# A change to a kernel

A Trainium2 kernel in Tile for eight cores. Each change is traced through the code before it is run; then its result is given, and at the end why.

## The inputs

From the reference program:

~~~python
D_MODEL = 1024
BATCH = 1
SEQ = 2048
DEPTH = 1
D_MIX = D_MODEL
D_A = D_MIX // 4
D_B = D_MIX // 4
D_C = D_MIX // 2
A_HEADS = 4
A_HEAD_DIM = D_A // A_HEADS
SGU_CHUNK = 128
CONV_WIDTH = 31
C_HEADS = 4
C_HEAD_DIM = D_C // C_HEADS
HGRN_CHUNK = 64
LN_EPS = 1e-5
DEEPNORM_ALPHA = (2 * DEPTH) ** 0.25
DEEPNORM_BETA = (8 * DEPTH) ** -0.25
SPLIT_SIZES = (D_A, D_A, D_A, D_B, D_B, D_B, D_C, D_C, D_C, D_C)
D_IN = 3 * D_A + 3 * D_B + 4 * D_C
kernel_name = "hybrid_sgu_conformer_hgrn2_deepnorm"
_first_inputs = setup_float32
_narrow_inputs = setup_float32
~~~

The reference program's inputs, by name, type and shape, before any split over the cores:

~~~text
x: bfloat16 [1, 2048, 1024]
w_in: bfloat16 [1, 1024, 3584]
sgu_ln_g: bfloat16 [1, 256]
sgu_ln_b: bfloat16 [1, 256]
sgu_w: bfloat16 [1, 4, 128, 128]
sgu_b: bfloat16 [1, 4, 128]
conv_w: bfloat16 [1, 31, 256]
conv_b: bfloat16 [1, 256]
conv_ln_g: bfloat16 [1, 256]
conv_ln_b: bfloat16 [1, 256]
hgrn_lb: bfloat16 [1, 512]
hgrn_norm_g: bfloat16 [1, 512]
w_out: bfloat16 [1, 1024, 1024]
post_ln_g: bfloat16 [1, 1024]
post_ln_b: bfloat16 [1, 1024]
~~~

## The kernel

This version passes the check below. Lines that stand in the diff are not repeated here, as marked.

~~~python
import ml_dtypes
import numpy as np
import concourse.bass as bass
import concourse.tile as tile
from concourse import mybir
from concourse.libnrt import PhysicalAddress, get_dma_mask_from_physical
from concourse.replica_groups import logical_to_physical_core_id
F32 = mybir.dt.float32
BF = mybir.dt.bfloat16
U8 = mybir.dt.uint8
AF = mybir.ActivationFunctionType
ALU = mybir.AluOpType
ET = mybir.EngineType
ALPHA = 2.0 ** 0.25
# ... lines 15 to 22 stand in the diff
    eye = np.eye(128, dtype=np.float32)
    m32 = np.zeros((128, 32), np.float32)
    m32[np.arange(128), np.arange(128) % 32] = 1.0
    f = np.concatenate([eye, np.triu(np.ones((128, 128), np.float32)), m32], axis=1).astype(ml_dtypes.bfloat16)
    m = np.zeros((128, len(LEVELS), 64), np.uint8)
    for li, h in enumerate(LEVELS):
        ts = [t for t in range(128) if (t // h) % 2 == 1]
        for j, t in enumerate(ts):
            lo = (t // (2 * h)) * 2 * h
            m[lo:lo + h, li, j] = 1
    mb = m.reshape(128, -1).view(ml_dtypes.bfloat16)
    return np.ascontiguousarray(np.concatenate([f, mb], axis=1))
def _route_to_rank0(arm, rank):
    base = arm.logical - arm.logical % 8
    dst = logical_to_physical_core_id(base, arm.node_id_4)
    src = logical_to_physical_core_id(base + rank, arm.node_id_4)
    return dst, get_dma_mask_from_physical(src, dst)
def kernel(tc, ins, outs):
    nc = tc.nc
    out = outs[0]
    x, w_in, w_out = ins["x"], ins["w_in"], ins["w_out"]
    v, s, g, te = nc.vector, nc.scalar, nc.gpsimd, nc.tensor
    NCST = 288 + len(LEVELS) * 32
    const_d = nc.inline_tensor(_consts(), name="const_c")
    with (
        tc.tile_pool(name="cst", bufs=1) as cst,
        tc.tile_pool(name="wts", bufs=1) as wts,
        tc.tile_pool(name="act", bufs=1) as act,
        tc.tile_pool(name="lvl", bufs=2) as lvl,
        tc.tile_pool(name="mp", bufs=3) as mp,
        tc.tile_pool(name="dr", bufs=1, space=bass.MemoryType.DRAM) as dr,
        tc.tile_pool(name="pj", bufs=2, space=bass.MemoryType.PSUM) as pj,
        tc.tile_pool(name="ps", bufs=2, space=bass.MemoryType.PSUM) as ps,
        tc.tile_pool(name="pz", bufs=1, space=bass.MemoryType.PSUM) as pz,
    ):
        kon = cst.tile([128, NCST], BF, name="kon")
# ... lines 59 to 64 stand in the diff
        xn = act.tile([128, 2, 1024], BF, name="xn")
        xh = act.tile([32, 1024], BF, name="xh")
        v.memset(xh[:].bitcast(F32), 0.0)
        cwr = cst.tile([64, 128], BF, name="cwr")
        v.memset(cwr[:].bitcast(F32), 0.0)
        vec = cst.tile([10, 128], BF, name="vec")
        for gi in range(8):
            na = 4 if gi < 7 else 3
            if gi % 2 == 0:
                eng = g
            else:
                eng = nc.scalar
            eng.dma_start(out=cwr[8 * gi:8 * gi + 8, 0:32 * na].rearrange("b (a c) -> b a c", c=32),
                          in_=ins["conv_w"][0, 4 * gi:4 * gi + na, :].rearrange("a (b c) -> b a c", c=32))
        g.dma_start(out=vec[0:2, :], in_=ins["conv_b"].rearrange("o (c p) -> (o c) p", p=128))
        g.dma_start(out=vec[2:4, :], in_=ins["conv_ln_g"].rearrange("o (c p) -> (o c) p", p=128))
        g.dma_start(out=vec[4:6, :], in_=ins["conv_ln_b"].rearrange("o (c p) -> (o c) p", p=128))
        g.dma_start(out=vec[6:10, :], in_=ins["hgrn_norm_g"].rearrange("o (c p) -> (o c) p", p=128))
        pid = nc.sync.partition_id()
        xrows = x.rearrange("b s d -> (b s) d")
# ... lines 85 to 92 stand in the diff
            for i in range(parts):
                eng.dma_start(out=t[:, :, i * m:(i + 1) * m], in_=win[:, :, lo + i * m:lo + (i + 1) * m])
            wg[name] = t
        one_n = cst.tile([128, 128], BF, name="one_n")
        v.memset(one_n[:], 1.0 / 128)
        one_c = cst.tile([128, 128], BF, name="one_c")
# ... lines 99 to 105 stand in the diff
        hb = act.tile([128, 2, 292], BF, name="hb")
        v.memset(hb[:, :, 288:292].bitcast(F32), 0.0)
        pre_s = act.tile([128, 8, 64], BF, name="pre_s")
        v.memset(pre_s[:, 0, :].bitcast(F32), 0.0)
        suf = act.tile([128, 4, 256], F32, name="suf")
        g.memset(suf[:], 1.0)
        xT = act.tile([128, 8, 288], BF, name="xT")
        fT = act.tile([128, 4, 256], F32, name="fT")
        pre = act.tile([128, 4, 256], BF, name="pre")
        kT = act.tile([128, 4, 256], BF, name="kT")
        qT = act.tile([128, 4, 256], BF, name="qT")
        kk = act.tile([128, 4, 256], BF, name="kk")
        qq = act.tile([128, 4, 256], BF, name="qq")
        V = act.tile([128, 2, 512], BF, name="V")
        P = act.tile([128, 8, 128], BF, name="P")
        P01 = act.tile([128, 4, 128], BF, name="P01")
        msg = act.tile([128, 8, 66], BF, name="msg")
        got = act.tile([128, 8, 66], BF, name="got")
        run = act.tile([128, 7, 64], F32, name="run")
        Sb = act.tile([128, 8, 64], BF, name="Sb")
        sg = act.tile([128, 2, 288], BF, name="sg")
        yT = act.tile([128, 8, 256], BF, name="yT")
        agT = act.tile([128, 2, 256], BF, name="agT")
        bgT = act.tile([128, 2, 256], BF, name="bgT")
        cgT = act.tile([128, 4, 256], BF, name="cgT")
        hs = act.tile([128, 8, 286], BF, name="hs")
        vg = act.tile([128, 2, 256], BF, name="vg")
        vn = act.tile([128, 2, 256], BF, name="vn")
        uT = act.tile([128, 2, 256], BF, name="uT")
        wT = cst.tile([128, 4, 128], BF, name="wT")
        vT = cst.tile([128, 10], F32, name="vT")
        vga = cst.tile([128, 4], F32, name="vga")
        cb = act.tile([128, 2, 256], BF, name="cb")
        cen = act.tile([128, 2, 256], BF, name="cen")
        every = [wts.tile([128, 8, 1024], BF, name=f"every{t}") for t in range(2)]
        own = pid == 0
        orow = out.rearrange("b (r t p) d -> p (b r) t d", r=8, t=2)
        hdr = dr.tile([256, 292], BF, name="hdr")
        def projT(name, b0, nb, off=32, n=256, pool=None, tag="pj"):
            p = (pool or pj).tile([128, nb, n], F32, tag=tag, name="p_" + name)
            for b in range(nb):
                for k in range(8):
                    te.matmul(p[:, b, :], lhsT=wg[name][:, k, (b0 + b) * 128:(b0 + b + 1) * 128],
                              rhs=xT[:, k, off:off + n], start=(k == 0), stop=(k == 7))
            return p
        def projN(name, t, lo, n):
            p = pj.tile([128, n], F32, tag="pj", name="pn_" + name)
            for k in range(8):
# ... lines 154 to 178 stand in the diff
                def f_half(hp, p):
                    h2 = slice(hp * 2, hp * 2 + 2)
                    s.activation(out=fT[:, h2, :], in_=p[:], func=AF.Sigmoid)
                    s.activation(out=kT[:, h2, :], in_=p[:], func=AF.Sigmoid, scale=-1.0)
                    s.activation(out=pre[:, h2, :], in_=p[:], func=AF.Sigmoid)
                    for hd in range(hp * 2, hp * 2 + 2):
                        v.tensor_tensor_scan(out=sfx[:, hd, 0:256][:, ::-1], data0=fT[:, hd, ::-1], data1=ones[:],
                                             initial=1.0, op0=ALU.mult, op1=ALU.mult)
                    v.tensor_tensor(out=kk[:, h2, :], in0=kT[:, h2, :], in1=sfx[:, h2, 1:257], op=ALU.mult)
                p = f_proj(0)
                f_half(0, p)
                p1 = f_proj(1)
                pw = ps.tile([128, 64], BF, tag="ps", name="p_cw")
                te.transpose(pw[:], cwr[:], ident[0:64, 0:64])
                cwT = cst.tile([128, 64], BF, name="cwT")
                v.tensor_scalar(out=cwT[:], in0=pw[:], scalar1=0.5, scalar2=None, op0=ALU.mult)
                wst = cst.tile([128, 64, 32], BF, name="wst")
                g.tensor_tensor(out=wst[:], in0=m32.unsqueeze(1).broadcast_to([128, 64, 32]),
                                in1=cwT[:].unsqueeze(2).broadcast_to([128, 64, 32]), op=ALU.mult)
                f_half(1, p1)
                s.preload_act_table_set("silu_and_others")
                p = ps.tile([128, 8, 32], BF, tag="ps", name="p_xt")
                for k in range(8):
                    te.transpose(p[:, k, :], xh[:, k * 128:(k + 1) * 128], ident[0:32, 0:32])
                v.tensor_copy(out=xT[:, :, 0:32], in_=p[:])
                for l in range(1, 8):
                    tl = act.tile([128, 4, 256 >> l], F32 if l == 7 else BF, name=f"T{l}")
                    pv_ = T[1 << (l - 1)][:].rearrange("p h (b two) -> p h b two", two=2)
                    v.tensor_tensor(out=tl[:], in0=pv_[:, :, :, 0], in1=pv_[:, :, :, 1], op=ALU.mult)
                    T[1 << l] = tl
                for u in range(2):
                    v.tensor_copy(out=msg[:, u::2, 64:66].bitcast(F32), in_=sfx[:, :, 0:1])
                for hp in range(2):
                    p = projT("cq", hp * 2, 2)
                    s.activation(out=qT[:, hp * 2:hp * 2 + 2, :], in_=p[:], func=AF.Silu)
                Ms, pend = {}, {}
                def views(h):
                    return lambda ap: ap[:].rearrange("p n (b two h) -> p n b two h", two=2, h=h)
                def up(h):
                    bv, nb = views(h), 128 // h
                    M = mp.tile([128, 4, 256], BF, name="M")
                    Ms[h] = M
                    Mv, prev, sufv, qv, kv = bv(M), bv(pre), bv(suf), bv(qT), bv(kT)
                    if h == 1:
                        g.tensor_copy(out=Mv[:, :, :, 0, :], in_=kv[:, :, :, 0, :])
                        g.tensor_copy(out=sufv[:, :, :, 0, :], in_=prev[:, :, :, 1, :])
                    else:
                        g.tensor_tensor(out=Mv[:, :, :, 0, :], in0=kv[:, :, :, 0, :], in1=sufv[:, :, :, 0, :], op=ALU.mult)
                    v.tensor_tensor(out=Mv[:, :, :, 1, :], in0=qv[:, :, :, 1, :], in1=prev[:, :, :, 1, :], op=ALU.mult)
                    if h < 128:
                        Tv = T[h][:].rearrange("p n (b two) -> p n b two", two=2)
                        if h > 1:
                            g.tensor_tensor(out=sufv[:, :, :, 0, :], in0=sufv[:, :, :, 0, :],
                                            in1=Tv[:, :, :, 1].unsqueeze(3).broadcast_to([128, 4, nb, h]), op=ALU.mult)
                        v.tensor_tensor(out=prev[:, :, :, 1, :], in0=prev[:, :, :, 1, :],
                                        in1=Tv[:, :, :, 0].unsqueeze(3).broadcast_to([128, 4, nb, h]), op=ALU.mult)
                    else:
                        v.tensor_tensor(out=qq[:, :, 0:128], in0=qT[:, :, 0:128], in1=pre[:, :, 0:128], op=ALU.mult)
                def gram(h):
                    M = Ms[h]
                    if h < 32:
                        pm = ps.tile([128, 8, 64], F32, tag="ps", name="p_m")
                        for t in range(2):
                            for hd in range(4):
                                r = M[:, hd, t * 128:(t + 1) * 128].rearrange("p (b two h) -> p b two h", two=2, h=h)[:, :, 1, :]
                                te.matmul(pm[:, t * 4 + hd, :], lhsT=M[:, hd, t * 128:(t + 1) * 128], rhs=r, start=True, stop=True)
                    elif h < 128:
                        pm = ps.tile([128, 8, 64], F32, tag="ps", name="p_m")
                        for b in range(64 // h):
                            lo = 2 * h * b
                            for t in range(2):
                                for hd in range(4):
                                    te.matmul(pm[lo:lo + h, t * 4 + hd, 0:h], lhsT=M[:, hd, t * 128 + lo:t * 128 + lo + h],
                                              rhs=M[:, hd, t * 128 + lo + h:t * 128 + lo + 2 * h], start=True, stop=True, tile_position=(0, lo))
                    else:
                        pm = ps.tile([128, 4, 128], F32, tag="ps", name="p_m2")
                        for hd in range(4):
                            te.matmul(pm[:, hd, :], lhsT=M[:, hd, 0:128], rhs=M[:, hd, 128:256], start=True, stop=True)
                    pend[h] = pm
                def merge(h):
                    pm = pend[h]
                    if h < 32:
                        Pv = P[:].rearrange("p n (b two h) -> p n b two h", two=2, h=h)[:, :, :, 1, :]
                        mk = maskt[:, LEVELS.index(h), :].rearrange("p (b h) -> p b h", h=h).unsqueeze(1).broadcast_to([128, 8, 64 // h, h])
                        v.copy_predicated(out=Pv, mask=mk, data=pm[:].rearrange("p n (b h) -> p n b h", h=h))
                    elif h < 128:
                        for b in range(64 // h):
                            lo = 2 * h * b
                            s.copy(out=P[lo:lo + h, :, lo + h:lo + 2 * h], in_=pm[lo:lo + h, :, 0:h])
                    else:
                        s.copy(out=P01[:], in_=pm[:])
                        for hd in range(4):
                            s.activation(out=qq[:, hd, 128:256], in_=Ms[128][:, hd, 128:256], func=AF.Copy, scale=T[128][:, hd, 0:1])
                def diag(t):
                    pd = ps.tile([128, 4, 128], F32, tag="ps", name="p_d")
                    for h in range(4):
                        te.matmul(pd[:, h, :], lhsT=kT[:, h, t * 128:(t + 1) * 128], rhs=qT[:, h, t * 128:(t + 1) * 128], start=True, stop=True)
                    v.tensor_tensor(out=P[:, t * 4:t * 4 + 4, :], in0=pd[:], in1=ident.unsqueeze(1).broadcast_to([128, 4, 128]), op=ALU.mult)
                sgp = []
                def glu(c):
                    p = projT("bv", 2 + c, 1, off=0, n=288)
                    s.activation(out=sg[:, c, :], in_=p[:, 0, :], func=AF.Tanh, scale=0.5)
                def val(c):
                    sgp.append(projT("bv", c, 1, off=0, n=288, pool=pz, tag=f"z0{c}"))
                def hmul(c):
                    v.scalar_tensor_tensor(out=hb[:, c, 0:288], in0=sg[:, c, :], scalar=1.0, in1=sgp[c][:, 0, :], op0=ALU.add, op1=ALU.mult)
                def ci(t):
                    p = projN("ci", t, 0, 512)
                    s.copy(out=V[:, t, :], in_=p[:])
                def vgate(t):
                    p = projN("auv", t, 256, 256)
                    s.activation(out=vg[:, t, :], in_=p[:], func=AF.Gelu_apprx_tanh)
                glu(0)
                up(1)
                diag(0)
                diag(1)
                glu(1)
                gram(1)
                up(2)
                merge(1)
                val(0)
                gram(2)
                up(4)
                merge(2)
                val(1)
                hmul(0)
                gram(4)
                up(8)
                hmul(1)
                merge(4)
                load_w("bg", 1280, 256)
                nc.sync.dma_start(out=hdr[:].rearrange("(c p) t -> p c t", p=128), in_=hb[:])
                sw = cst.tile([128, 4, 128], BF, name="sw")
                nc.sync.dma_start(out=sw[:], in_=ins["sgu_w"].rearrange("o h t s -> t (o h) s"))
                lng = cst.tile([128, 256], BF, name="lng")
                lnb = cst.tile([128, 256], BF, name="lnb")
                nc.sync.dma_start(out=lng[:], in_=ins["sgu_ln_g"].broadcast_to([128, 256]))
                nc.sync.dma_start(out=lnb[:], in_=ins["sgu_ln_b"].broadcast_to([128, 256]))
                for a in range(4):
                    nc.sync.dma_start(out=hs[32 * a:32 * a + 32, :, :], in_=hdr[:].rearrange("(b c) t -> c b t", c=32)[:, :, a:a + 286])
                bsb = cst.tile([128, 2, 128], BF, name="bsb")
                for h in range(4):
                    nc.sync.dma_start(out=bsb[64 * (h % 2):64 * (h % 2) + 64, h // 2, :],
                                      in_=ins["sgu_b"][0, h:h + 1, :].broadcast_to([64, 128]))
                ci(0)
                pk = pz.tile([128, 8, 128], BF, tag="z10", name="p_k")
                for hd in range(4):
                    for t in range(2):
                        te.transpose(pk[:, hd * 2 + t, :], kk[:, hd, t * 128:(t + 1) * 128], ident)
                kn = act.tile([128, 8, 128], BF, name="kn")
                s.copy(out=kn[:, 0:4, :], in_=pk[:, 0:4, :])
                s.copy(out=kn[:, 4:8, :], in_=pk[:, 4:8, :])
                gram(8)
                up(16)
                merge(8)
                ci(1)
                s.preload_act_table_set("gelu_apprx_tanh_and_others")
                gram(16)
                up(32)
                merge(16)
                vgate(0)
                pS = pz.tile([128, 4, 128], F32, tag="z11", name="p_S")
                for hd in range(4):
                    for t in range(2):
                        te.matmul(pS[:, hd, :], lhsT=kn[:, hd * 2 + t, :], rhs=V[:, t, hd * 128:(hd + 1) * 128], start=(t == 0), stop=(t == 1))
                s.copy(out=msg[:, :, 0:64], in_=pS[:].rearrange("p h (u v) -> p (h u) v", u=2))
                gram(32)
                merge(32)
                up(64)
                inc = cc.remote_dma_broadcast_einops(got[:], msg[:], remote_sem=cc.sems[0], rearrange="R P S F -> S P R F")
                cc.wait_inc(cc.sems[0], inc, acquire=[got[:]])
# ... lines 350 to 356 stand in the diff
                up(128)
                pv = pz.tile([128, 10], BF, tag="z10", name="p_v")
                te.transpose(pv[:], vec[:], ident[0:10, 0:10])
                v.tensor_copy(out=vT[:], in_=pv[:])
                v.tensor_scalar(out=vga[:], in0=vT[:, 6:10], scalar1=1.0 / ALPHA, scalar2=None, op0=ALU.mult)
                p = projT("auv", 0, 2)
                s.activation(out=uT[:], in_=p[:], func=AF.Gelu_apprx_tanh)
                s.preload_act_table_set("silu_and_others")
                gram(128)
                merge(128)
                mva = act.tile([128, 2, 2], F32, name="mva")
                for t in range(2):
                    st = act.tile([128, 6], F32, name=f"st{t}")
# ... lines 370 to 376 stand in the diff
                                           in1=got[:, j, 0:64], op0=ALU.mult, op1=ALU.add)
# ... lines 378 to 383 stand in the diff
                g.dma_start(out=pg[:], in_=ins["post_ln_g"].broadcast_to([128, 1024]))
                g.dma_start(out=pb[:], in_=ins["post_ln_b"].broadcast_to([128, 1024]))
                for t in range(2):
                    v.tensor_scalar(out=vn[:, t, :], in0=vg[:, t, :], scalar1=mva[:, t, 0:1], scalar2=mva[:, t, 1:2], op0=ALU.subtract, op1=ALU.mult)
                v.tensor_tensor(out=vn[:], in0=vn[:], in1=lng[:].unsqueeze(1).broadcast_to([128, 2, 256]), op=ALU.mult)
                v.tensor_tensor(out=vn[:], in0=vn[:], in1=lnb[:].unsqueeze(1).broadcast_to([128, 2, 256]), op=ALU.add)
                v.tensor_scalar(out=bsb[:], in0=bsb[:], scalar1=1.0 / ALPHA, scalar2=None, op0=ALU.mult)
                pc = pz.tile([128, 2, 256], F32, tag="z11", name="p_c")
                for c in range(2):
                    for gi in range(8):
                        for i in range(4):
                            cb_ = c * 4 + i
                            te.matmul(pc[32 * i:32 * i + 32, c, :], lhsT=wst[:, gi * 8 + cb_, :], rhs=hs[:, cb_, 2 + 4 * gi:258 + 4 * gi],
                                      start=(gi == 0), stop=(gi == 7), tile_position=(0, 32 * i))
                for c in range(2):
                    s.activation(out=cb[:, c, :], in_=pc[:, c, :], func=AF.Identity, bias=vT[:, c:c + 1])
                pw = pz.tile([128, 4, 128], BF, tag="z10", name="p_w")
# ... lines 401 to 450 stand in the diff
                        vs = slice(hd * 128, (hd + 1) * 128)
                        te.matmul(p[:, hd, :], lhsT=V[:, 0, vs], rhs=(P01 if t else P)[:, hd, :], start=True, stop=False, skip_group_check=True)
                        if t:
# ... lines 454 to 481 stand in the diff
                                      start=(first and k == ks[0]), stop=(last and k == ks[-1]), skip_group_check=True)
                        if first:
# ... lines 484 to 547 stand in the diff
~~~

## The check

Each version is built for the chip and then run in the instruction-level simulator with its race detector on. The run must end, and the outputs must be finite and agree with the reference within bounds. A version can fail by a data race, a semaphore race, a deadlock, NaN or inf, wrong values, a read of memory that it has not written, or a refusal by the build. The simulator fills memory that was never written with NaN and refuses most reads of bytes that still belong to an earlier tile. Tile gives a tile its slot at its first write; tiles of one tag take their slots in the order in which the code first writes them, while other ready work may be reordered; a deadlock over slots is found when the kernel is built. The race detector takes semaphore waits and drains, with what follows from them, as order. Queue order serves between TensorE's matmuls and transposes, except in the row-tile case below; on another engine it does not order a compute instruction's write after an earlier compute instruction's read, whatever the distance. It also counts as data races, when nothing orders them, two engines on one PSUM bank and 32-partition quadrant, reads included; two matmuls from different row tiles of one tiling mode into one bank and quadrant; and two Pool instructions in which different Q7 cores both read or both write the same 16 partitions, the cores being counted from each operand's start partition. A wait on an engine's compute instruction covers its earlier compute instructions. Most reads of SBUF or PSUM bytes last written under another tensor's name are refused, padding included.

## Change 1, to the kernel above

~~~diff
--- before.py
+++ after.py
@@ -15,8 +15,7 @@
 EPS = 1e-5
 GROUPS = [list(range(8))]
 LEVELS = [1, 2, 4, 8, 16]
-SEND_GROUPS = [[1, 4, 5], [2, 3, 6, 7]]
-SLOT = {r: r for r in range(8)}
+SEND_GROUPS = [[1], [4, 5], [2, 3, 6, 7]]
 def input_shard_spec():
     return {}
 def _consts():
@@ -59,6 +58,10 @@
         nc.scalar.dma_start(out=kon[:], in_=const_d[:, :])
         ident, caus, m32 = kon[:, 0:128], kon[:, 128:256], kon[:, 256:288]
         maskt = kon[:, 288:NCST].bitcast(U8).rearrange("p (l j) -> p l j", j=64)
+        wg = {}
+        win = w_in.rearrange("o (k p) e -> p (o k) e", p=128)
+        wg["cf"] = wts.tile([128, 8, 512], BF, name="w_cf")
+        nc.scalar.dma_start(out=wg["cf"][:, 0:4, 0:256], in_=win[:, 0:4, 2048:2304])
         s.preload_act_table_set("sigmoid_and_others")
         ones = cst.tile([128, 256], BF, name="ones")
         v.memset(ones[:], 1.0)
@@ -85,8 +88,6 @@
         nc.sync.dma_start(out=xn[:, 0, :], in_=xrows[bass.ds(pid * 256, 128), :])
         nc.sync.dma_start(out=xn[:, 1, :], in_=xrows[bass.ds(pid * 256 + 128, 128), :])
         hoff = nc.sync.snap((pid + 7) % 8)
-        wg = {}
-        win = w_in.rearrange("o (k p) e -> p (o k) e", p=128)
         def load_w(name, lo, n=512, parts=1, eng=nc.sync):
             t = wts.tile([128, 8, n], BF, name="w_" + name)
             m = n // parts
@@ -99,7 +100,7 @@
         v.memset(one_c[:], 1.0 / 256)
         epsc = cst.tile([128, 1], F32, name="epsc")
         v.memset(epsc[:], EPS)
-        mhalf = cst.tile([128, 2], F32, name="mhalf")
+        mhalf = cst.tile([128, 4], F32, name="mhalf")
         v.memset(mhalf[:], -0.5)
         sfx = act.tile([128, 4, 258], F32, name="sfx")
         v.memset(sfx[:, :, 256:258], 1.0)
@@ -154,25 +155,26 @@
                 te.matmul(p[:], lhsT=xT[:, k, 32 + t * 128:160 + t * 128], rhs=wg[name][:, k, lo:lo + n],
                           start=(k == 0), stop=(k == 7))
             return p
-        with tc.collective(replica_groups=GROUPS, shared_outs=[got[:], Sb[:]] + [e[:, 1:8, :] for e in every], sems=8) as cc:
+        with tc.collective(replica_groups=GROUPS, shared_outs=[got[:], Sb[:]] + [e[:, 1:8, :] for e in every], sems=11) as cc:
             with tc.manual_schedule():
                 warm = pj.tile([128, 256], F32, tag="pj", name="p_warm")
                 for _ in range(14):
                     te.matmul(warm[:], lhsT=ones[:, 0:128], rhs=ones[:], start=True, stop=True)
-                load_w("cf", 2048, parts=2)
+                nc.sync.dma_start(out=wg["cf"][:, 4:8, 0:256], in_=win[:, 4:8, 2048:2304])
+                nc.sync.dma_start(out=wg["cf"][:, :, 256:512], in_=win[:, :, 2304:2560])
                 nc.sync.dma_start(out=xh[:, :], in_=xrows[bass.ds(hoff * 256 + 224, 32), :], cond=(pid > 0))
                 load_w("cq", 1536, parts=2)
                 load_w("bv", 768, parts=2)
                 load_w("ci", 2560)
                 load_w("auv", 0)
                 load_w("ag", 512, 256)
-                for t in range(2):
-                    for half in range(2):
+                for half in range(2):
+                    for t in range(2):
                         p = pj.tile([128, 4, 128], BF, tag="pj", name="p_xt")
                         for k in range(4):
                             kx = half * 4 + k
                             te.transpose(p[:, k, :], xn[:, t, kx * 128:(kx + 1) * 128], ident)
-                        v.tensor_copy(out=xT[:, half * 4:half * 4 + 4, 32 + t * 128:160 + t * 128], in_=p[:])
+                        (s.copy if t else v.tensor_copy)(out=xT[:, half * 4:half * 4 + 4, 32 + t * 128:160 + t * 128], in_=p[:])
                 T = {1: fT}
                 def f_proj(hp):
                     return projT("cf", hp * 2, 2)
@@ -350,7 +352,6 @@
                 load_w("cg", 3072, eng=g)
                 wo = wts.tile([128, 8, 1024], BF, name="wo")
                 wor = w_out.rearrange("o (k p) e -> p (o k) e", p=128)
-                g.dma_start(out=wo[:, 0:4, :], in_=wor[:, 0:4, :])
                 vgate(1)
                 gram(64)
                 merge(64)
@@ -370,7 +371,7 @@
                     v.bn_stats(out=st[:], in_=vg[:, t, :])
                     v.bn_aggr(out=mva[:, t, :], in_=st[:])
                 v.tensor_scalar(out=mva[:, :, 1], in0=mva[:, :, 1], scalar1=EPS, scalar2=None, op0=ALU.add)
-                g.tensor_tensor(out=mva[:, :, 1], in0=mva[:, :, 1], in1=mhalf[:], op=ALU.pow)
+                g.tensor_tensor(out=mva[:, :, 1], in0=mva[:, :, 1], in1=mhalf[:, 0:2], op=ALU.pow)
                 v.tensor_copy(out=run[:, 0, :], in_=got[:, 0, 0:64])
                 for j in range(1, 7):
                     v.scalar_tensor_tensor(out=run[:, j, :], in0=run[:, j - 1, :], scalar=got[:, j, 64:66].bitcast(F32),
@@ -378,6 +379,7 @@
                 v.tensor_copy(out=pre_s[:, 1:8, :], in_=run[:])
                 inc = cc.remote_dma_broadcast_einops(Sb[:], pre_s[:], remote_sem=cc.sems[1], rearrange="R P S F -> S P R F")
                 cc.wait_inc(cc.sems[1], inc, acquire=[Sb[:]])
+                g.dma_start(out=wo[:, 0:4, :], in_=wor[:, 0:4, :])
                 g.dma_start(out=wo[:, 4:8, :], in_=wor[:, 4:8, :])
                 pg = cst.tile([128, 1024], BF, name="pg")
                 pb = cst.tile([128, 1024], BF, name="pb")
@@ -401,50 +403,33 @@
                 for h in range(4):
                     te.transpose(pw[:, h, :], sw[:, h, :], ident)
                 v.scalar_tensor_tensor(out=wT[:], in0=pw[:], scalar=1.0 / ALPHA, in1=caus.unsqueeze(1).broadcast_to([128, 4, 128]), op0=ALU.mult, op1=ALU.mult)
-                pag = projT("ag", 0, 2)
-                s.activation(out=agT[:], in_=pag[:], func=AF.Silu)
-                g.tensor_tensor(out=agT[:], in0=agT[:], in1=uT[:], op=ALU.mult)
-                pm = pz.tile([128, 256], F32, tag="z00", name="p_mean")
-                for c in range(2):
-                    te.matmul(pm[:], lhsT=one_c[:], rhs=cb[:, c, :], start=(c == 0), stop=(c == 1))
-                v.tensor_tensor(out=cen[:], in0=cb[:], in1=pm[:].unsqueeze(1).broadcast_to([128, 2, 256]), op=ALU.subtract)
-                csq = act.tile([128, 2, 256], BF, name="csq")
-                s.activation(out=csq[:], in_=cen[:], func=AF.Square)
-                p = projT("bg", 0, 2)
-                s.activation(out=bgT[:], in_=p[:], func=AF.Silu)
-                pvr = pz.tile([128, 2], F32, tag="z01", name="p_var")
-                for t in range(2):
-                    for c in range(2):
-                        te.matmul(pvr[:, t:t + 1], lhsT=csq[:, c, t * 128:(t + 1) * 128], rhs=one_c[:, 0:1], start=(c == 0), stop=(c == 1))
-                bve = act.tile([128, 2], F32, name="bve")
-                brs = act.tile([128, 2], BF, name="brs")
-                v.tensor_scalar(out=bve[:], in0=pvr[:], scalar1=EPS, scalar2=None, op0=ALU.add)
-                g.tensor_tensor(out=brs[:], in0=bve[:], in1=mhalf[:], op=ALU.pow)
-                pms = []
-                for pr in range(2):
-                    pm = ps.tile([128, 2, 128], F32, tag="ps", name="p_mx")
-                    for t in range(2):
+                def gate(name, t, dst):
+                    nb = wg[name].shape[2] // 128
+                    p = pj.tile([128, nb, 128], F32, tag="pj", name=f"p_{name}{t}")
+                    for b in range(nb):
+                        for k in range(8):
+                            te.matmul(p[:, b, :], lhsT=wg[name][:, k, b * 128:(b + 1) * 128],
+                                      rhs=xT[:, k, 32 + t * 128:160 + t * 128], start=(k == 0), stop=(k == 7))
+                    s.activation(out=dst[:, :, t * 128:(t + 1) * 128], in_=p[:], func=AF.Silu)
+                def a_gate(t):
+                    cs = slice(t * 128, (t + 1) * 128)
+                    gate("ag", t, agT)
+                    g.tensor_tensor(out=agT[:, :, cs], in0=agT[:, :, cs], in1=uT[:, :, cs], op=ALU.mult)
+                pmx = {}
+                def sgu_mm(t):
+                    pm = pz.tile([128, 2, 128], F32, tag=f"z{1 - t}0", name="p_mx")
+                    for pr in range(2):
                         for hh in range(2):
                             hd = pr * 2 + hh
-                            te.matmul(pm[64 * hh:64 * hh + 64, t, :], lhsT=vn[:, t, hd * 64:(hd + 1) * 64], rhs=wT[:, hd, :], start=True, stop=True)
-                    pms.append(pm)
-                for pr in range(2):
+                            te.matmul(pm[64 * hh:64 * hh + 64, pr, :], lhsT=vn[:, t, hd * 64:(hd + 1) * 64], rhs=wT[:, hd, :], start=True, stop=True)
+                    pmx[t] = pm
+                def y_a(t):
+                    cs = slice(t * 128, (t + 1) * 128)
                     tmp = lvl.tile([128, 2, 128], BF, name="tmpa")
-                    v.tensor_tensor(out=tmp[:], in0=pms[pr][:], in1=bsb[:, pr, :].unsqueeze(1).broadcast_to([128, 2, 128]), op=ALU.add)
-                    v.tensor_tensor(out=yT[:, pr, :], in0=tmp[:].rearrange("p t c -> p (t c)"), in1=agT[:, pr, :], op=ALU.mult)
-                def cgate(hp):
-                    p = projT("cg", hp * 2, 2)
-                    s.activation(out=cgT[:, hp * 2:hp * 2 + 2, :], in_=p[:], func=AF.Silu)
-                cgate(0)
-                prb = pz.tile([128, 256], F32, tag="z10", name="p_rb")
-                for t in range(2):
-                    te.matmul(prb[:, t * 128:(t + 1) * 128], lhsT=brs[:, t:t + 1].broadcast_to([128, 128]), rhs=ident, start=True, stop=True)
-                v.tensor_tensor(out=cen[:], in0=cen[:], in1=prb[:].unsqueeze(1).broadcast_to([128, 2, 256]), op=ALU.mult)
-                for c in range(2):
-                    s.activation(out=cb[:, c, :], in_=cen[:, c, :], func=AF.Silu, scale=vT[:, 2 + c:3 + c], bias=vT[:, 4 + c:5 + c])
-                v.scalar_tensor_tensor(out=yT[:, 2:4, :], in0=bgT[:], scalar=1.0 / ALPHA, in1=cb[:], op0=ALU.mult, op1=ALU.mult)
+                    v.tensor_tensor(out=tmp[:], in0=pmx[t][:], in1=bsb[:], op=ALU.add)
+                    v.tensor_tensor(out=yT[:, 0:2, cs], in0=tmp[:], in1=agT[:, :, cs], op=ALU.mult)
                 Sv = Sb[:].rearrange("p (h u) v -> p h (u v)", u=2)
-                po, zp = {}, {}
+                po, osq, og, rsb, zp = {}, {}, {}, {}, {}
                 def o_mm(t):
                     p = ps.tile([128, 4, 128], F32, tag="ps", name="p_o")
                     for hd in range(4):
@@ -454,28 +439,32 @@
                             te.matmul(p[:, hd, :], lhsT=V[:, 1, vs], rhs=P[:, 4 + hd, :], start=False, stop=False, skip_group_check=True)
                         te.matmul(p[:, hd, :], lhsT=Sv[:, hd, :], rhs=qq[:, hd, t * 128:(t + 1) * 128], start=False, stop=True, skip_group_check=True)
                     po[t] = p
-                osq, og = {}, {}
-                def o_sq(t):
                     osq[t] = lvl.tile([128, 4, 128], BF, name="osq")
-                    s.activation(out=osq[t][:], in_=po[t][:], func=AF.Square)
+                    s.activation(out=osq[t][:], in_=p[:], func=AF.Square)
+                def o_ms(t):
+                    pm = pz.tile([128, 4], F32, tag=f"z{1 - t}1", name="p_ms")
+                    for hd in range(4):
+                        te.matmul(pm[:, hd:hd + 1], lhsT=osq[t][:, hd, :], rhs=one_n[:, 0:1], start=True, stop=True)
+                    ms = act.tile([128, 4], F32, name=f"ms{t}")
+                    rsb[t] = act.tile([128, 4], BF, name=f"rsb{t}")
+                    v.tensor_scalar(out=ms[:], in0=pm[:], scalar1=EPS, scalar2=None, op0=ALU.add)
+                    g.tensor_tensor(out=rsb[t][:], in0=ms[:], in1=mhalf[:], op=ALU.pow)
                 def o_gate(t):
                     cs = slice(t * 128, (t + 1) * 128)
                     og[t] = lvl.tile([128, 4, 128], BF, name="og")
                     for hd in range(4):
                         v.scalar_tensor_tensor(out=og[t][:, hd, :], in0=po[t][:, hd, :], scalar=vga[:, hd:hd + 1], in1=cgT[:, hd, cs], op0=ALU.mult, op1=ALU.mult)
-                def o_rms(t):
+                def o_out(t):
                     cs = slice(t * 128, (t + 1) * 128)
-                    pr_ = pj.tile([128, 4, 128], F32, tag="pj", name="p_r")
-                    te.matmul(pr_[:], lhsT=one_n[:], rhs=osq[t][:], start=True, stop=True)
-                    r = lvl.tile([128, 4, 128], BF, name="rr")
-                    rl = lvl.tile([128, 4, 128], F32, name="rl")
-                    s.activation(out=rl[:], in_=pr_[:], func=AF.Ln, bias=epsc[:])
-                    s.activation(out=r[:], in_=rl[:], func=AF.Exp, scale=-0.5)
-                    v.tensor_tensor(out=yT[:, 4:8, cs], in0=og[t][:], in1=r[:], op=ALU.mult)
+                    pr_ = pz.tile([128, 4, 128], F32, tag=f"z{1 - t}1", name="p_r")
+                    for hd in range(4):
+                        te.matmul(pr_[:, hd, :], lhsT=rsb[t][:, hd:hd + 1].broadcast_to([128, 128]), rhs=ident, start=True, stop=True)
+                    v.tensor_tensor(out=yT[:, 4:8, cs], in0=og[t][:], in1=pr_[:], op=ALU.mult)
                 def z_mm(t, ks, first=False, last=False):
                     for n in range(2):
                         if first:
-                            zp[t, n] = pz.tile([128, 512], F32, tag=f"z{t}{n}", name="p_z")
+                            zp[t, n] = (pz.tile([128, 512], F32, tag=f"z0{n}", name="p_z") if t == 0 else
+                                        pj.tile([128, 512], F32, tag="pj", name="p_z"))
                         p = zp[t, n]
                         for k in ks:
                             te.matmul(p[:], lhsT=yT[:, k, t * 128:(t + 1) * 128], rhs=wo[:, k, n * 512:(n + 1) * 512],
@@ -484,64 +473,94 @@
                             for b in range(4):
                                 te.matmul(p[:, b * 128:(b + 1) * 128], lhsT=xT[:, n * 4 + b, 32 + t * 128:160 + t * 128], rhs=ident,
                                           start=False, stop=False, skip_group_check=True)
-                fst = [act.tile([128, 2, 6], F32, name=f"fst{t}") for t in range(2)]
-                fmv = [act.tile([128, 2], F32, name=f"fmv{t}") for t in range(2)]
-                def stats(t):
-                    st, mv = fst[t], fmv[t]
+                def norm(t):
+                    st = act.tile([128, 2, 6], F32, name=f"fst{t}")
+                    mv = act.tile([128, 2], F32, name=f"fmv{t}")
+                    ve = act.tile([128, 2], F32, name=f"fve{t}")
                     for n in range(2):
                         v.bn_stats(out=st[:, n, :], in_=zp[t, n][:])
                     v.bn_aggr(out=mv[:], in_=st[:].rearrange("p a b -> p (a b)"))
-                    v.tensor_scalar(out=mv[:, 1:2], in0=mv[:, 1:2], scalar1=EPS / ALPHA ** 2, scalar2=None, op0=ALU.add)
-                    g.tensor_tensor(out=mv[:, 1:2], in0=mv[:, 1:2], in1=mhalf[:, 0:1], op=ALU.pow)
-                    v.tensor_scalar(out=mv[:, 0:1], in0=mv[:, 0:1], scalar1=mv[:, 1:2], scalar2=-1.0, op0=ALU.mult, op1=ALU.mult)
-                def norm(t):
-                    mv = fmv[t]
+                    v.tensor_scalar(out=ve[:, 0:1], in0=mv[:, 1:2], scalar1=EPS / ALPHA ** 2, scalar2=None, op0=ALU.add)
+                    g.tensor_tensor(out=ve[:, 1:2], in0=ve[:, 0:1], in1=mhalf[:, 0:1], op=ALU.pow)
+                    h = [slice(0, 512), slice(512, 1024)]
+                    o = [every[t][:, 0, h[n]] for n in range(2)]
                     for n in range(2):
-                        sl = slice(n * 512, (n + 1) * 512)
-                        nb_ = every[t][:, 0, sl]
-                        s.activation(out=nb_, in_=zp[t, n][:], func=AF.Identity, scale=mv[:, 1:2], bias=mv[:, 0:1])
-                        v.tensor_tensor(out=nb_, in0=nb_, in1=pg[:, sl], op=ALU.mult)
-                        v.tensor_tensor(out=nb_, in0=nb_, in1=pb[:, sl], op=ALU.add)
+                        v.scalar_tensor_tensor(out=o[n], in0=zp[t, n][:], scalar=mv[:, 0:1], in1=pg[:, h[n]], op0=ALU.subtract, op1=ALU.mult)
+                    s.activation(out=o[1], in_=o[1], func=AF.Copy, scale=ve[:, 1:2])
+                    v.scalar_tensor_tensor(out=o[0], in0=o[0], scalar=ve[:, 1:2], in1=pb[:, h[0]], op0=ALU.mult, op1=ALU.add)
+                    v.tensor_tensor(out=o[1], in0=o[1], in1=pb[:, h[1]], op=ALU.add)
+                def send(pi):
+                    t, lo, hi = pieces[pi]
+                    for arm in tc.SwitchCoreId([ET.Pool], n=256):
+                        r_ = arm.logical % 8
+                        if r_ == 0:
+                            if pi == 0:
+                                cc.wait_entry_barrier(synchronizes=[e[:, 1:8, :] for e in every])
+                            for gi, grp in enumerate(SEND_GROUPS):
+                                n = sum(bin(_route_to_rank0(arm, q)[1]).count("1") for q in grp)
+                                cc.wait_inc(cc.sems[2 + 3 * pi + gi], n, acquire=[every[t][:, q, lo:hi] for q in grp])
+                            continue
+                        dst, mask = _route_to_rank0(arm, r_)
+                        pa = PhysicalAddress.from_phys(dst, node_id=arm.node_id_4)
+                        gi = [r_ in grp for grp in SEND_GROUPS].index(True)
+                        cc.remote_dma(every[t][:, r_, lo:hi], every[t][:, 0, lo:hi], remote_sem=cc.sems[2 + 3 * pi + gi],
+                                      pid=pa.pnc, routing_id=pa.rid, dma_engine_mask=mask)
+                pieces = [(0, 0, 1024), (1, 0, 512), (1, 512, 1024)]
+                a_gate(0)
+                pm = pz.tile([128, 256], F32, tag="z00", name="p_mean")
+                for c in range(2):
+                    te.matmul(pm[:], lhsT=one_c[:], rhs=cb[:, c, :], start=(c == 0), stop=(c == 1))
+                v.tensor_tensor(out=cen[:], in0=cb[:], in1=pm[:].unsqueeze(1).broadcast_to([128, 2, 256]), op=ALU.subtract)
+                csq = act.tile([128, 2, 256], BF, name="csq")
+                s.activation(out=csq[:], in_=cen[:], func=AF.Square)
+                gate("bg", 0, bgT)
+                pvr = pz.tile([128, 2], F32, tag="z01", name="p_var")
+                for t in range(2):
+                    for c in range(2):
+                        te.matmul(pvr[:, t:t + 1], lhsT=csq[:, c, t * 128:(t + 1) * 128], rhs=one_c[:, 0:1], start=(c == 0), stop=(c == 1))
+                bve = act.tile([128, 2], F32, name="bve")
+                brs = act.tile([128, 2], BF, name="brs")
+                v.tensor_scalar(out=bve[:], in0=pvr[:], scalar1=EPS, scalar2=None, op0=ALU.add)
+                g.tensor_tensor(out=brs[:], in0=bve[:], in1=mhalf[:, 0:2], op=ALU.pow)
                 o_mm(0)
-                o_sq(0)
+                sgu_mm(0)
+                y_a(0)
+                o_ms(0)
+                gate("cg", 0, cgT)
+                prb = pz.tile([128, 256], F32, tag="z00", name="p_rb")
+                for t in range(2):
+                    te.matmul(prb[:, t * 128:(t + 1) * 128], lhsT=brs[:, t:t + 1].broadcast_to([128, 128]), rhs=ident, start=True, stop=True)
+                v.tensor_tensor(out=cen[:], in0=cen[:], in1=prb[:].unsqueeze(1).broadcast_to([128, 2, 256]), op=ALU.mult)
+                for c in range(2):
+                    s.activation(out=cb[:, c, :], in_=cen[:, c, :], func=AF.Silu, scale=vT[:, 2 + c:3 + c], bias=vT[:, 4 + c:5 + c])
+                o_gate(0)
+                z_mm(0, [0, 1], first=True)
+                o_out(0)
+                a_gate(1)
+                gate("bg", 1, bgT)
+                v.scalar_tensor_tensor(out=yT[:, 2:4, 0:128], in0=bgT[:, :, 0:128], scalar=1.0 / ALPHA, in1=cb[:, :, 0:128], op0=ALU.mult, op1=ALU.mult)
+                z_mm(0, [4, 5, 6, 7])
+                z_mm(0, [2, 3], last=True)
+                v.scalar_tensor_tensor(out=yT[:, 2:4, 128:256], in0=bgT[:, :, 128:256], scalar=1.0 / ALPHA, in1=cb[:, :, 128:256], op0=ALU.mult, op1=ALU.mult)
                 o_mm(1)
-                o_sq(1)
-                cgate(1)
-                s.preload_act_table_set("natural_log_exp_and_others")
-                o_gate(0)
-                o_rms(0)
-                z_mm(0, [0, 1], first=True)
+                sgu_mm(1)
+                o_ms(1)
+                y_a(1)
+                gate("cg", 1, cgT)
+                norm(0)
+                send(0)
                 o_gate(1)
-                o_rms(1)
-                z_mm(0, [2, 3])
-                z_mm(0, [4, 5, 6, 7], last=True)
                 z_mm(1, [0, 1], first=True)
-                stats(0)
+                o_out(1)
                 z_mm(1, [2, 3])
                 z_mm(1, [4, 5, 6, 7], last=True)
-                norm(0)
-                stats(1)
                 norm(1)
-            pieces = [(0, 0, 1024), (1, 0, 512), (1, 512, 1024)]
-            for pi, (t, lo, hi) in enumerate(pieces):
-                for arm in tc.SwitchCoreId([ET.Pool], n=256):
-                    r_ = arm.logical % 8
-                    if r_ == 0:
-                        if pi == 0:
-                            cc.wait_entry_barrier(synchronizes=[e[:, 1:8, :] for e in every])
-                        for gi, grp in enumerate(SEND_GROUPS):
-                            n = sum(bin(_route_to_rank0(arm, q)[1]).count("1") for q in grp)
-                            cc.wait_inc(cc.sems[2 + 2 * pi + gi], n, acquire=[every[t][:, SLOT[q], lo:hi] for q in grp])
-                        continue
-                    dst, mask = _route_to_rank0(arm, r_)
-                    pa = PhysicalAddress.from_phys(dst, node_id=arm.node_id_4)
-                    gi = 0 if r_ in SEND_GROUPS[0] else 1
-                    cc.remote_dma(every[t][:, SLOT[r_], lo:hi], every[t][:, 0, lo:hi], remote_sem=cc.sems[2 + 2 * pi + gi],
-                                  pid=pa.pnc, routing_id=pa.rid, dma_engine_mask=mask)
+                send(1)
+                send(2)
         ov = out.rearrange("o (a c b t p) d -> p (o a) c b t d", a=2, c=2, b=2, t=2)
         for t, lo, hi in pieces:
             nc.sync.dma_start(out=ov[:, 0, 0, 0, t, lo:hi], in_=every[t][:, 0, lo:hi], cond=own)
-            nc.sync.dma_start(out=ov[:, 0, 0, 1, t, lo:hi], in_=every[t][:, SLOT[1], lo:hi], cond=own)
-            nc.sync.dma_start(out=ov[:, 1, 0, :, t, lo:hi], in_=every[t][:, SLOT[4]:SLOT[5] + 1, lo:hi], cond=own)
-            nc.sync.dma_start(out=ov[:, 0, 1, :, t, lo:hi], in_=every[t][:, SLOT[2]:SLOT[3] + 1, lo:hi], cond=own)
-            nc.sync.dma_start(out=ov[:, 1, 1, :, t, lo:hi], in_=every[t][:, SLOT[6]:SLOT[7] + 1, lo:hi], cond=own)
+            nc.sync.dma_start(out=ov[:, 0, 0, 1, t, lo:hi], in_=every[t][:, 1, lo:hi], cond=own)
+            nc.sync.dma_start(out=ov[:, 1, 0, :, t, lo:hi], in_=every[t][:, 4:5 + 1, lo:hi], cond=own)
+            nc.sync.dma_start(out=ov[:, 0, 1, :, t, lo:hi], in_=every[t][:, 2:3 + 1, lo:hi], cond=own)
+            nc.sync.dma_start(out=ov[:, 1, 1, :, t, lo:hi], in_=every[t][:, 6:7 + 1, lo:hi], cond=own)
~~~

### Trace

1. Inventory, in diff order.
 - `SEND_GROUPS` becomes three groups and `SLOT` goes.
 - `wg`, `win` and the `cf` tile move up, with one quarter loaded from the ACT queue.
 - `mhalf` grows to [128,4]; `sems=8` becomes 11.
 - The other `cf` pieces are loaded on sync. The xT transposes are looped half-first, with `s.copy` evacuating t=1.
 - The `wo[:, 0:4, :]` load moves after the second broadcast's wait.
 - The gate projections and SGU are redone per token half, and rms is rewritten. New on their PSUM tags are `p_mx` on `z{1-t}0`, `p_ms` and `p_r` on `z{1-t}1`, and `p_rb` on `z00`. `zp[0,n]` sits on `z0n` and `zp[1,n]` on `pj`.
 - `norm` is rewritten, and the sends move inside the manual schedule.
 - The output DMAs use literal slots.

2. Is `cf` fully written? The pieces are k 0:4 × 0:256 (scalar), k 4:8 × 0:256 (sync) and k 0:8 × 256:512 (sync). Source columns 2048:2304 and 2304:2560 match the old `lo=2048, n=512`. Together they cover 8×512, all under the tile `w_cf`, and `f_proj(0)` comes later. Complete.

3. xT evacuation: each `p_xt` is [128,4,128] BF, 1 KiB, on `pj` with two slots. Trips are (half 0,t 0), (0,1), (1,0), (1,1). Each tile has a single reader, VectorE or ScalarE, and columns 32:160 and 160:288 are both filled for all eight k. ScalarE may read PSUM and write SBUF. Nothing is missed.

4. Semaphores: `cc.sems[2 + 3 * pi + gi]`. The first trip gives 2,3,4, the middle 5,6,7, the last 8,9,10. The largest index, 10, fits `sems=11`, and indices 0 and 1 stay with the broadcasts. Rank 1 maps to gi 0, ranks 4 and 5 to gi 1, ranks 2, 3, 6 and 7 to gi 2, so each sender increments the semaphore its group's wait counts. No semaphore serves two pieces.

5. Does the send inside the schedule stall Pool in a cycle? On rank 0, `send(0)` waits for the other ranks' piece before the Pool `pow` of `norm(1)`. Senders take the other arm and do not wait for rank 0's later pieces there. That costs rank 0 latency and makes no cross-core cycle on the printed lines.

6. New arithmetic.
 - `o_ms`: lhsT `osq[t][:, hd, :]` has 128 features by 128 tokens and rhs is 1/128, so `pm[:, hd]` is a per-token mean square.
 - `p_r`: lhsT is `rsb` broadcast to 128 columns and rhs is `ident`, so every output row holds rsb[n] for token n. This matches the feature-by-token layout of `og`.
 - `p_mx` is now [.., pr, token] and `bsb` is [128,2,128] with the pair in the middle, so the addition fits.
 - `norm`: (z−mean)·pg·rstd+pb, the same value in another order.
 - Each new VectorE instruction has one PSUM tensor input, and Pool `pow` reads only SBUF.

7. PSUM tags on the first half.
 - z00 holds `p_mean`, then `p_rb`, then `zp[0,0]`; z01 holds `p_var`, then `zp[0,1]`.
 - z10 holds `p_w`, then `p_mx`(t=0); z11 holds `p_c`, then `p_ms`(0), then `p_r`(0).
 - Each predecessor's reader is written before the successor's first matmul: `cen` multiplies `prb` before `z_mm(0, [0, 1], first=True)`, and `y_a(0)` reads `p_mx`. In order, these slots are handed on.

8. PSUM tags on the second half. With t=1, `tag=f"z{1 - t}0"` gives z00 and `tag=f"z{1 - t}1"` gives z01, both in a pool with `bufs=1`. `zp[0,0]` and `zp[0,1]` occupy those two. `z_mm(0, [2, 3], last=True)` completes their sums, but their only printed readers are in `norm(0)`: `v.bn_stats(out=st[:, n, :], in_=zp[t, n][:])` and the two `v.scalar_tensor_tensor(out=o[n], in0=zp[t, n][:], ...)`. Where is `norm(0)`? The order is `o_mm(1)`, `sgu_mm(1)`, `o_ms(1)`, `y_a(1)`, `gate("cg", 1, cgT)`, `norm(0)`. The new tiles are therefore written before the old ones are released.

9. Is that only a stall of TensorE, or a cycle? TensorE reaches `sgu_mm(1)`, whose first matmul needs z00 and so waits for VectorE's reads in `norm(0)`. VectorE, in the order written, first meets `v.tensor_scalar(out=ms[:], in0=pm[:], ...)` of `o_ms(1)`. Its `pm` comes from a matmul that follows `sgu_mm(1)` on TensorE and itself needs z01. Next is `tmp` of `y_a(1)`, which reads `pmx[1]`. Only after these does `bn_stats` of `norm(0)` come. The Trainium skill gives VectorE's queue as strict FIFO, so `bn_stats` cannot pass a waiting `tensor_scalar`. Thus z00 waits on `norm(0)`, `norm(0)` waits behind `o_ms(1)`, and `o_ms(1)` waits on z00 and z01.

10. Could reordering open it? `norm(0)` up to its zp reads needs nothing from the second half: `mv` comes from zp alone, and the two reads of zp need only `mv` and `pg`. A scheduler that moved those instructions above `o_ms(1)` would free both banks. The code stands under `with tc.manual_schedule():`, whose name points to keeping the written order. Its implementation is not shown, so some chance of passing remains.

11. Remaining slots. `pj` carries the per-half gates, each read by one ACTIVATE, then `zp[1,0]` and `zp[1,1]` in its two slots with no later `pj` user. `ps` carries only `p_o` for t=0 and t=1 in this tail. `p_r`(1) on z01 follows `norm(0)`, so it adds no second cycle. The moved `wo` load still precedes the first `z_mm`.

12. Weighing: values, semaphore indices and coverage hold. The one fault found is the slot cycle on z00 and z01 between `sgu_mm(1)`/`o_ms(1)` and the later `norm(0)`. In written order it is certain and would be met when slots are assigned at build. The forecast is a deadlock, with the doubt resting on how freely the manual schedule reorders VectorE work.

Verdict before the run: it deadlocks (chance of passing: 24 in 100).

### Result

The version deadlocked.

~~~text
concourse.bass_interp.DeadlockException: Deadlock detected!
Tile p_mx_973 (needed by I-974, InstMatmult from kernel.py::424) is waiting for a slot of tag 'z00' of pool 'pz' (bufs=1); all of that tag's slots are held by p_z_887.
If the tiles on a line above must be live at the same time, raise bufs= for their tag or give some of them another tag.
Core 0, ins I-975, InstMatmult from kernel.py::424 deadlocked waiting for instruction I-974, InstMatmult from kernel.py::424 to start in instruction I-975
Core 0, ins I-976, InstMatmult from kernel.py::424 deadlocked waiting for instruction I-974, InstMatmult from kernel.py::424 to start in instruction I-976
Core 0, ins I-979, InstMatmult from kernel.py::447 deadlocked waiting for instruction I-977, InstMatmult from kernel.py::424 to start in instruction I-979
Core 0, ins I-980, InstMatmult from kernel.py::447 deadlocked waiting for instruction I-979, InstMatmult from kernel.py::447 to start in instruction I-980
Core 0, ins I-981, InstMatmult from kernel.py::447 deadlocked waiting for instruction I-980, InstMatmult from kernel.py::447 to start in instruction I-981
Core 0, ins I-981, InstMatmult from kernel.py::447 deadlocked waiting for instruction I-979, InstMatmult from kernels/tile_own_9
~~~

## Trying a fix

Steps 8 and 9 found this cycle: I-974 is `sgu_mm(1)`'s first matmul, `p_mx_973` its tile and `p_z_887` is `zp[0,0]` on z00. `p_ms` and `p_r` repeat the slip on z01. Constant tags z10 and z11, already released by `y_a(0)` and `o_out(0)`, keep the order.

~~~diff
--- before.py
+++ after.py
@@ -418,5 +418,5 @@
                 pmx = {}
                 def sgu_mm(t):
-                    pm = pz.tile([128, 2, 128], F32, tag=f"z{1 - t}0", name="p_mx")
+                    pm = pz.tile([128, 2, 128], F32, tag="z10", name="p_mx")
                     for pr in range(2):
                         for hh in range(2):
@@ -443,5 +443,5 @@
                     s.activation(out=osq[t][:], in_=p[:], func=AF.Square)
                 def o_ms(t):
-                    pm = pz.tile([128, 4], F32, tag=f"z{1 - t}1", name="p_ms")
+                    pm = pz.tile([128, 4], F32, tag="z11", name="p_ms")
                     for hd in range(4):
                         te.matmul(pm[:, hd:hd + 1], lhsT=osq[t][:, hd, :], rhs=one_n[:, 0:1], start=True, stop=True)
@@ -457,5 +457,5 @@
                 def o_out(t):
                     cs = slice(t * 128, (t + 1) * 128)
-                    pr_ = pz.tile([128, 4, 128], F32, tag=f"z{1 - t}1", name="p_r")
+                    pr_ = pz.tile([128, 4, 128], F32, tag="z11", name="p_r")
                     for hd in range(4):
                         te.matmul(pr_[:, hd, :], lhsT=rsb[t][:, hd:hd + 1].broadcast_to([128, 128]), rhs=ident, start=True, stop=True)
~~~

z10 passes from `p_mx`(0) to `p_mx`(1); z11 from `p_ms`(0) to `p_r`(0), `p_ms`(1) and `p_r`(1), each read before its successor. z00 and z01 end with `zp[0,n]`. No tag or bank is added, so PSUM stays at eight banks. What remains is a second fault that the deadlock hid, above all in the sends now inside the manual schedule; a pass is likely. Chance of passing: 82 in 100.

The patched version passed the check.

The run confirms that moving the three tiles to z10 and z11 ends the deadlock, and the check found no second fault behind it; the patched version was not run on a chip. It cures the fault. "`p_ms` and `p_r` repeat the slip on z01" is false for `p_r`: for t=1 it follows `norm(0)`, and no run shows that its hunk was needed. Given up is a separate bank for each half. Writing `norm(0)` before `sgu_mm(1)` would also release z00 and z01 in time, but that was not run.

## Why change 1 failed

The deciding rule is that a `bufs=1` slot is held until its tile's readers are done. It comes from the message and the code; that VectorE's written order closes the loop is likely, as no VectorE instruction is printed. Before the change `p_mx` stood on `ps`, a tag with two slots that `zp` never used, and the rms sum stood on `pj`.

On a chip. The build stops while the instructions are being ordered, so no program exists and nothing reaches a chip.

The trace in hindsight. The forecast was right, and for the right cause: steps 8 and 9 decided it.

Step 5 is false in "`send(0)` waits for the other ranks' piece before the Pool `pow` of `norm(1)`" and in the "rank 0 latency" that it draws from that wait. By default `cc.wait_inc` only declares a coming count and holds no engine; later accesses to the `acquire=` buffers wait.

Step 6 is false in "Each new VectorE instruction has one PSUM tensor input": it is at most one. The last two VectorE instructions of `norm` and the multiply by `agT` in `y_a` have none.

Step 10's doubt is settled as to the outcome: the reads in `norm(0)` were not moved ahead far enough to free z00. The z01 half of step 9 is not named in the message, and no run tested it alone. The patched version passed with the sends still inside the manual schedule.

To carry over. When a new tile needs a slot that an earlier tile of its tag still holds, check that nothing the earlier tile's last reader must wait for needs the new tile. Under a manual schedule, count the instructions written before that reader on its engine. Writing the reader before the new tile's first write is the simple safe order.
